# A change to a kernel

A Trainium2 kernel in Tile. Each change is traced through the code before it is run; then its result is given, and at the end why.

## The reference

~~~python
import jax, jax.numpy as jnp
from jax import lax
import numpy as np
D_MODEL = 1024
BATCH = 1
SEQ = 2048
DEPTH = 1
CHUNK = 64
N_MIXERS = 2
CONV_WIDTH = 3
N_HEADS = 16
HEAD_DIM = D_MODEL // N_HEADS
LEFT_CHUNKS = 8
BAND = (LEFT_CHUNKS + 1) * CHUNK
MAX_REL_DIST = 256
N_REL = 2 * MAX_REL_DIST + 1
D_FF = (((8 * D_MODEL + 2) // 3 + 255) // 256) * 256
N_CONV_LAYERS = (DEPTH + N_MIXERS - 1) // N_MIXERS
N_ATTN_LAYERS = DEPTH // N_MIXERS
N_ADA = 6
RMS_EPS = 1e-6
NEG_INF = -1e30
kernel_name = "hybrid_conv_chunkattn_sandwich_adaln"
def rms_norm(x, g):
    xf = x.astype(jnp.float32)
    y = xf * lax.rsqrt(jnp.mean(xf * xf, axis=-1, keepdims=True) + RMS_EPS)
    return (y * g.astype(jnp.float32)).astype(x.dtype)
def modulate(h, shift, scale):
    return h * (1.0 + scale[:, None, :]) + shift[:, None, :]
def short_conv_mixer(h, w_in, w_conv, w_out):
    d = h.shape[-1]
    bcv = h @ w_in
    gate_b, gate_c, v = jnp.split(bcv, 3, axis=-1)
    u = gate_c * v
    conv = lax.conv_general_dilated(
        u, w_conv[:, None, :].astype(u.dtype),
        window_strides=(1,), padding=[(CONV_WIDTH - 1, 0)],
        dimension_numbers=("NWC", "WIO", "NWC"), feature_group_count=d)
    return (gate_b * conv) @ w_out
def _rel_bias_index():
    qi = np.arange(CHUNK)[:, None]
    kj = np.arange(BAND)[None, :]
    dist = qi + LEFT_CHUNKS * CHUNK - kj
    return (np.clip(dist, -MAX_REL_DIST, MAX_REL_DIST) + MAX_REL_DIST).astype(np.int32)
def chunked_rel_attention(h, w_qkv, rel_bias, w_out):
    b, s, d = h.shape
    n_chunks = s // CHUNK
    qkv = (h @ w_qkv).reshape(b, s, 3, N_HEADS, HEAD_DIM)
    q = qkv[:, :, 0] * (HEAD_DIM ** -0.5)
    k = qkv[:, :, 1]
    v = qkv[:, :, 2]
    pad = ((0, 0), (LEFT_CHUNKS * CHUNK, 0), (0, 0), (0, 0))
    k_pad = jnp.pad(k, pad)
    v_pad = jnp.pad(v, pad)
    q_chunks = q.reshape(b, n_chunks, CHUNK, N_HEADS, HEAD_DIM).transpose(1, 0, 2, 3, 4)
    bias = rel_bias.astype(jnp.float32)[:, jnp.asarray(_rel_bias_index())]
    key_slot = jnp.arange(BAND)
    def one_chunk(args):
        n, qc = args
        kb = lax.dynamic_slice_in_dim(k_pad, n * CHUNK, BAND, axis=1)
        vb = lax.dynamic_slice_in_dim(v_pad, n * CHUNK, BAND, axis=1)
        scores = jnp.einsum("bqhd,bkhd->bhqk", qc, kb).astype(jnp.float32) + bias[None]
        valid = key_slot >= (LEFT_CHUNKS - n) * CHUNK
        scores = jnp.where(valid[None, None, None, :], scores, NEG_INF)
        p = jax.nn.softmax(scores, axis=-1).astype(vb.dtype)
        return jnp.einsum("bhqk,bkhd->bqhd", p, vb)
    out = lax.map(one_chunk, (jnp.arange(n_chunks, dtype=jnp.int32), q_chunks))
    out = out.transpose(1, 0, 2, 3, 4).reshape(b, s, d)
    return out @ w_out
def swiglu(h, w_gate_up, w_down):
    g, u = jnp.split(h @ w_gate_up, 2, axis=-1)
    return (jax.nn.silu(g) * u) @ w_down
def setup_inputs(seed: int = 0) -> dict:
    key = jax.random.key(seed)
    ks = jax.random.split(key, 14)
    f32 = jnp.float32
    sd = D_MODEL ** -0.5
    x = jax.random.normal(ks[0], (BATCH, SEQ, D_MODEL), f32)
    c = jax.random.normal(ks[1], (BATCH, D_MODEL), f32)
    ada_w = jax.random.normal(ks[2], (DEPTH, D_MODEL, N_ADA * D_MODEL), f32) * (0.5 * sd)
    ada_b = jax.random.normal(ks[3], (DEPTH, N_ADA * D_MODEL), f32) * 0.02
    norm_gains = 1.0 + 0.02 * jax.random.normal(ks[4], (DEPTH, 4, D_MODEL), f32)
    conv_w_in = jax.random.normal(ks[5], (N_CONV_LAYERS, D_MODEL, 3 * D_MODEL), f32) * sd
    conv_w = jax.random.normal(ks[6], (N_CONV_LAYERS, CONV_WIDTH, D_MODEL), f32) * (CONV_WIDTH ** -0.5)
    conv_w_out = jax.random.normal(ks[7], (N_CONV_LAYERS, D_MODEL, D_MODEL), f32) * sd
    attn_w_qkv = jax.random.normal(ks[8], (N_ATTN_LAYERS, D_MODEL, 3 * D_MODEL), f32) * sd
    attn_rel_bias = jax.random.normal(ks[9], (N_ATTN_LAYERS, N_HEADS, N_REL), f32) * 0.1
    attn_w_out = jax.random.normal(ks[10], (N_ATTN_LAYERS, D_MODEL, D_MODEL), f32) * sd
    ffn_w_gate_up = jax.random.normal(ks[11], (DEPTH, D_MODEL, 2 * D_FF), f32) * sd
    ffn_w_down = jax.random.normal(ks[12], (DEPTH, D_FF, D_MODEL), f32) * (D_FF ** -0.5)
    return {"x": x, "c": c, "ada_w": ada_w, "ada_b": ada_b, "norm_gains": norm_gains,
            "conv_w_in": conv_w_in, "conv_w": conv_w, "conv_w_out": conv_w_out,
            "attn_w_qkv": attn_w_qkv, "attn_rel_bias": attn_rel_bias, "attn_w_out": attn_w_out,
            "ffn_w_gate_up": ffn_w_gate_up, "ffn_w_down": ffn_w_down}
def reference(x, c, ada_w, ada_b, norm_gains, conv_w_in, conv_w, conv_w_out,
              attn_w_qkv, attn_rel_bias, attn_w_out, ffn_w_gate_up, ffn_w_down):
    c_act = jax.nn.silu(c)
    for i in range(DEPTH):
        mod = c_act @ ada_w[i] + ada_b[i]
        sh_m, sc_m, g_m, sh_f, sc_f, g_f = jnp.split(mod, N_ADA, axis=-1)
        h = modulate(rms_norm(x, norm_gains[i, 0]), sh_m, sc_m)
        j = i // N_MIXERS
        if i % N_MIXERS == 0:
            h = short_conv_mixer(h, conv_w_in[j], conv_w[j], conv_w_out[j])
        else:
            h = chunked_rel_attention(h, attn_w_qkv[j], attn_rel_bias[j], attn_w_out[j])
        x = x + g_m[:, None, :] * rms_norm(h, norm_gains[i, 1])
        h = modulate(rms_norm(x, norm_gains[i, 2]), sh_f, sc_f)
        h = swiglu(h, ffn_w_gate_up[i], ffn_w_down[i])
        x = x + g_f[:, None, :] * rms_norm(h, norm_gains[i, 3])
    return x
_drawn_inputs = setup_inputs
def setup_inputs(seed=0):
    import zlib
    import numpy as np
    out = dict(_drawn_inputs(seed))
    spreads = {}
    factors = {'norm_gains': 3.769}
    for name, (base, spread) in spreads.items():
        noise = np.random.default_rng([zlib.crc32(name.encode()), seed]).standard_normal(out[name].shape)
        drawn = base * np.exp(spread * noise) if base else spread * noise
        out[name] = __import__('jax').numpy.asarray(drawn.astype(out[name].dtype))
    for name, factor in factors.items():
        out[name] = (out[name] * factor).astype(out[name].dtype)
    return out
~~~

## The kernel

This version passes the check below. Parts that the changes do not touch are left out, as marked.

~~~python
from contextlib import ExitStack
from functools import partial
import numpy as np
import concourse.bass as bass
import concourse.tile as tile
from concourse import mybir
from concourse._compat import with_exitstack
F32 = mybir.dt.float32
F32R = mybir.dt.float32r
AF = mybir.ActivationFunctionType
ALU = mybir.AluOpType
P = 128
D = 1024
T = 2048
FF = 2816
KD = D // P
NF = FF // P
FH = NF // 2
EPS = 1e-6
CH = 512
NU = 2
KQ = FH // 2
QW = KQ * 2 * P
PARTS = ((0, 512), (512, 1024), (1024, QW))
LEAD = 3
UNSPLIT = {"P5": "c"}
EARLY = 5
# ... lines 28 to 34 stand in the diff
LEAD_TURN = ("P1", "P2", "P7", "P6", "P5", "P3", "P4")
STEP_TURN = ("P1", "P2", "P6", "P5", "P3", "P7", "P4")
INNER_TURN = ("P1", "P7", "P6", "P4", "P5", "P2", "P3")
EARLY_TURN = ("P1", "P2", "P6", "P7", "P5", "P4", "P3")
FIRST_OF = {"P1": "11", "P7": "22", "P6": "21", "P3": "12"}
SECOND_OF = {"P2": "11", "P5": "22", "P4": "21"}
LAST_OF = {"P2": "11", "P5": "22", "P4": "21", "P3": "12"}
PLAIN = {"P2": 0, "P3": 0, "P7": 1, "P4": 1}
RAW_BLOCK = {"P1": 0, "P2": 3, "P3": 2}
@with_exitstack
def hybrid_conv_layer(
    ctx: ExitStack,
    tc: tile.TileContext,
    x: bass.AP,
    xt_d: bass.AP,
    vec: bass.AP,
    eye: bass.AP,
    ada1: bass.AP,
    ada: bass.AP,
    c_row: bass.AP,
    w_in: bass.AP,
    w_out: bass.AP,
    w_gu: bass.AP,
    w_down: bass.AP,
    w_rest: bass.AP,
    out: bass.AP,
):
    nc = tc.nc
    class Engine:
        def __init__(self, engine):
            self.engine = engine
        def __getattr__(self, op):
            f = getattr(self.engine, op)
            def emit(*args, **kwargs):
                return tc.keep_in_program_order(f(*args, **kwargs))
            return emit
    V, A, PE, G, SP = map(Engine, (nc.vector, nc.scalar, nc.tensor, nc.gpsimd, nc.sync))
    const = ctx.enter_context(tc.tile_pool(name="const", bufs=1))
    bigs, pairs, raws, sb = (ctx.enter_context(tc.tile_pool(name=n, bufs=1)) for n in ("bigs", "pairs", "raws", "sb"))
    dram = ctx.enter_context(tc.tile_pool(name="dram", bufs=1, space=bass.MemoryType.DRAM))
    ps = ctx.enter_context(tc.tile_pool(name="ps", bufs=1, space=bass.MemoryType.PSUM))
    def big(name, dt=F32):
        return bigs.tile([P, 4, CH], dt, tag="big", bufs=NBIG, name=name)
    def raw(name):
        return raws.tile([P, CH], F32, tag="raw", bufs=NRAW, name=name)
    def pair(name):
        return pairs.tile([P, 2, CH], F32, tag="wp", bufs=NWP, name=name)
    def tmp(name):
        return sb.tile([P, CH + 2], F32, tag="tmp", bufs=NTMP, name=name)
    def small(n, name):
        return sb.tile([P, n], F32, tag="small", bufs=16, name=name)
    def bank(name):
        return ps.tile([P, CH], F32, tag="mm", bufs=8, name=name)
    now = [0]
    waiting = []
    def later(slots, f):
        waiting.append((now[0] + slots, len(waiting), f))
    def run(gen):
        def step():
            n = next(gen, None)
            if n is not None:
                later(n, step)
        step()
    def due():
        while True:
            ready = [w for w in waiting if w[0] <= now[0]]
            if not ready:
                return
            for w in sorted(ready, key=lambda w: w[:2]):
                waiting.remove(w)
                w[2]()
    def spare_bank():
        s = slots[min(int(now[0]), len(slots) - 1)]
        return s.ph.kind in ("in", "gu") or s.op not in ("P1", "P2")
    vt = const.tile([P, 112 + 24], F32, name="vt")[:, :112]
    A.dma_start(vt, vec)
    ident = const.tile([P, P], F32, name="ident")
    c_half = [tmp(f"c1_{h}")[:, :CH] for h in range(2)]
    for h in range(2):
        A.dma_start(c_half[h], c_row[:, h * CH : (h + 1) * CH].to_broadcast((P, CH)))
# ... lines 115 to 134 left out
    def mods_later(ms, pace):
        s2 = {(m, h): sb.tile([P, KD], F32, tag="ms", bufs=4, name=f"ms{m}_{h}") for m in ms for h in range(2)}
        for h in range(2):
# ... lines 138 to 148 left out
            yield pace
            load(1)
            yield pace
            A.activation(row, row, AF.Silu)
            load(2)
            yield pace
            for i, (m, n) in enumerate(todo):
# ... lines 156 to 158 left out
                yield pace
# ... lines 160 to 174 left out
    def root(v, name):
        q = sb.tile([P, 4], F32, tag="q", bufs=8, name=name + "q")
        G.tensor_tensor(q, v, mhalf, ALU.pow)
# ... lines 178 to 196 left out
    def spread_later(q, name, put, lag=4):
        dg = diagonal(q, name)
        yield lag
        put(spread(dg, name))
    def keep_row(q, name):
        row = scratch([CH], name + "w")
        later(8, lambda: A.dma_start(row.rearrange("(p t) -> p t", t=4), q))
# ... lines 204 to 234 left out
        v = small(4, name + "v")
        V.tensor_tensor(v, s[0], s[1], ALU.add)
        V.tensor_scalar(v, v, EPS, None, ALU.add)
        yield 1
        q = yield from root(v, name)
        yield 1
        yield from spread_later(q, name, put, 6)
    def scratch(shape, name):
        return dram.tile(shape, F32, name=name)
    ops = ("A11", "A12", "A22", "S1", "S2", "S3", "S4")
    y_d = [{o: scratch([P, 4, CH], f"y{u}{o}") for o in ops} for u in range(NU)]
    act_d = [{o: scratch([P, FH, CH], f"act{u}{o}") for o in ops} for u in range(NU)]
    z_d = [[scratch([P, KD, CH], f"z{u}{c}") for c in range(2)] for u in range(NU)]
    x1_d = [[scratch([P, KD, CH], f"x1{u}{c}") for c in range(2)] for u in range(NU)]
    inner_d = {o: {i: scratch([P, KQ, CH], f"f{o}{i}") for i in ("S1", "S2", "S3", "S4")} for o in ops}
    weights = {"in": w_in, "out": w_out, "gu": w_gu, "down": w_down}
    kept = {}
    def width(kind, grp):
        return CH
    def load_block(kind, grp, b):
        n = width(kind, grp)
        t = raw(f"{kind}{grp}b{b}")
        SP.dma_start(t[:, :n], weights[kind][grp, b][:, :n])
        return t[:, :n]
    class Blocks:
        NEEDS = {"P1": ("11",), "P2": ("21",), "P7": ("12", "22"), "P6": ("12", "22", "11+")}
        AFTER = {"P5": ("P2", "P6")}
        FROM = {"11": 0, "12": 1, "22": 2, "21": 3, "11+": 0}
        def __init__(self, kind, grp):
            self.kind, self.grp, self.b, self.split, self.summed = kind, grp, {}, {}, set()
        def load(self, op):
            for i in self.NEEDS.get(op, ()):
                if i not in self.b:
                    self.b[i] = load_block(self.kind, self.grp, self.FROM[i])
        def sum(self, op):
            b = self.b
            if op in ("P7", "P6") and "T3" not in self.summed:
                self.summed.add("T3")
                V.tensor_tensor(b["12"], b["22"], b["12"], ALU.subtract)
            if op == "P6":
                V.tensor_tensor(b["11+"], b["12"], b["11+"], ALU.add)
            if op == "P5":
                V.tensor_tensor(b["21"], b["21"], b["11+"], ALU.subtract)
                V.tensor_tensor(b["11+"], b["22"], b["11+"], ALU.subtract)
        def operand(self, op):
            return self.b[{"P1": "11", "P2": "21", "P3": "22", "P4": "21", "P5": "11+", "P6": "11+", "P7": "12"}[op]]
    class Between(Blocks):
        TURN = ("P1", "P3", "P5", "P2", "P7", "P6", "P4")
        NEEDS = {"P1": ("11",), "P3": ("22",), "P5": ("12",), "P2": ("21",)}
        AFTER = {"P5": ("P1",), "P6": ("P5",), "P4": ("P2",)}
        def sum(self, op):
            b = self.b
            if op == "P5":
                V.tensor_tensor(b["11"], b["12"], b["11"], ALU.subtract)
            elif op == "P7":
                V.tensor_tensor(b["12"], b["22"], b["12"], ALU.subtract)
            elif op == "P6":
                V.tensor_tensor(b["11"], b["22"], b["11"], ALU.subtract)
            elif op == "P4":
                V.tensor_tensor(b["21"], b["21"], b["11"], ALU.subtract)
        def operand(self, op):
            return self.b[{"P1": "11", "P3": "22", "P5": "11", "P2": "21", "P7": "12", "P6": "11", "P4": "21"}[op]]
    class Single:
        AFTER = {}
        def __init__(self, kind, grp, cols):
            self.kind, self.grp, self.cols = kind, grp, cols
        def load(self, op):
            self.t = raw(f"{self.kind}{self.grp}{op}")[:, : self.cols.stop - self.cols.start]
            if op in ("P1", "P2", "P3"):
                src = weights[self.kind][self.grp, {"P1": 0, "P2": 3, "P3": 2}[op]]
            else:
                src = kept[self.kind, self.grp, op]
            SP.dma_start(self.t, src[:, self.cols])
        def sum(self, op):
            pass
        def operand(self, op):
            return self.t
    def block_sums(pace, E, load, n, store):
        b11, b12 = load(0), load(1)
        yield pace
        b22 = load(2)
        yield pace
        E.tensor_tensor(b11[:, :n], b12[:, :n], b11[:, :n], ALU.subtract)
        later(3, partial(store, "P5", b11))
        b21 = load(3)
        yield pace
        E.tensor_tensor(b12[:, :n], b22[:, :n], b12[:, :n], ALU.subtract)
        later(3, partial(store, "P7", b12))
        yield pace
        E.tensor_tensor(b22[:, :n], b22[:, :n], b11[:, :n], ALU.subtract)
        later(3, partial(store, "P6", b22))
        yield pace
        E.tensor_tensor(b21[:, :n], b21[:, :n], b22[:, :n], ALU.subtract)
        later(3, partial(store, "P4", b21))
        yield pace
    def sums_later(kind, grps, pace):
        for grp in grps:
            for op in ("P5", "P7", "P6", "P4"):
                kept[kind, grp, op] = scratch([P, CH], f"k{kind}{grp}{op}")
            store = lambda op, t, grp=grp: A.dma_start(kept[kind, grp, op], t)
            yield from block_sums(pace, G, partial(load_block, kind, grp), CH, store)
    outer_w = {op: [w_down[b, v] for v in range(4)] + [w_rest[b]] for op, b in RAW_BLOCK.items()}
    inner_w, rest_w = {}, {}
    def from_hbm(src, name):
        t = raw(name)
        SP.dma_start(t[:, : src.shape[-1]], src)
        return t
    def outer_sums(pace, E):
        for op in ("P5", "P7", "P6", "P4"):
            outer_w[op] = [scratch([P, QW], f"kdown{op}{v}") for v in range(4)] + [scratch([P, CH], f"kdown{op}r")]
        for v in range(5):
            for c0, c1 in PARTS if v < 4 else ((0, CH),):
                part = lambda t, c0=c0, c1=c1: t[:, c0:c1]
                src = [w_down[b, v] if v < 4 else w_rest[b] for b in range(4)]
                load = lambda b, src=src, part=part, v=v: from_hbm(part(src[b]), f"down{v}b{b}")
                store = lambda op, t, part=part, v=v, n=c1 - c0: A.dma_start(part(outer_w[op][v]), t[:, :n])
                yield from block_sums(pace, E, load, c1 - c0, store)
    def inner_sums(op, c0, c1, pace, E):
        src = outer_w[op]
        load = lambda v: from_hbm(src[v][:, c0:c1], f"downq{op}{v}")
        store = lambda o, t: A.dma_start(inner_w[op, o][:, c0:c1], t[:, : c1 - c0])
        yield from block_sums(pace, E, load, c1 - c0, store)
    def inner_rest(op, E):
        t = from_hbm(outer_w[op][4], f"downr{op}")
        rest_w[op] = scratch([P, 2 * P], f"rdown{op}")
        yield 3
        E.tensor_tensor(t[:, : 2 * P], t[:, : 2 * P], t[:, 2 * P :], ALU.subtract)
        yield 3
        A.dma_start(rest_w[op], t[:, : 2 * P])
    def all_inner_sums(op, first, every, pace, E):
        for o in ("P5", "P7", "P6", "P4"):
            inner_w[op, o] = scratch([P, QW], f"qdown{op}{o}")
        for n, (c0, c1) in enumerate(PARTS):
            schedule(first + n * every, lambda c0=c0, c1=c1: run(inner_sums(op, c0, c1, pace, E)))
        schedule(first + len(PARTS) * every - 1, lambda: run(inner_rest(op, E)))
    def feature_sums(o, m, pace, E):
        def load(u, k):
            t = raw(f"x{o}{u}{k}")
            SP.dma_start(t, act_d[u][o][:, k, :])
            return t
        def store(i, t):
            A.dma_start(inner_d[o][i][:, m, :], t)
        x21, x22 = load(1, m), load(1, KQ + m)
        yield pace
        x11 = load(0, m)
        yield pace
        E.tensor_tensor(x22, x21, x22, ALU.add)
        later(3, partial(store, "S1", x22))
        x12 = load(0, KQ + m)
        yield pace
        E.tensor_tensor(x21, x11, x21, ALU.subtract)
        later(3, partial(store, "S3", x21))
        yield pace
        E.tensor_tensor(x11, x22, x11, ALU.subtract)
        later(3, partial(store, "S2", x11))
        yield pace
        E.tensor_tensor(x12, x12, x11, ALU.subtract)
        later(3, partial(store, "S4", x12))
    class Piece:
        AFTER = {}
        def __init__(self, op, i, part):
            self.op, self.i, self.part, self.split = op, i, part, {}
            self.n = 4 * P if part < 2 or i in PLAIN else 2 * P
        def load(self, _):
            op, i = self.op, self.i
            c0, c1 = PARTS[self.part]
            src = outer_w[op][RAW_BLOCK[i]] if i in RAW_BLOCK else inner_w[op, i]
            self.t = raw(f"down{op}{i}")
            SP.dma_start(self.t[:, : c1 - c0], src[:, c0:c1])
            if self.n > c1 - c0:
                rest = rest_w[op] if i == "P4" else outer_w[op][4][:, : 2 * P] if i == "P2" else outer_w[op][4][:, 2 * P :]
                SP.dma_start(self.t[:, c1 - c0 : self.n], rest)
        def sum(self, op):
            pass
        def operand(self, op):
            return self.t[:, : self.n]
    class Weight:
        def __init__(self, kind, grp, op, of, keep=False, ks=None, whole_words=False):
            self.whole_words = whole_words
            self.kind, self.grp, self.op, self.of, self.keep = kind, grp, op, of, keep
            self.key = (kind, grp, op)
            self.n = of.n if kind == "down" else CH
            if ks:
                self.n = len(ks) * P
                self.of = Single(kind, grp, slice(ks[0] * P, (ks[-1] + 1) * P))
            elif of:
                of.split[op] = self
        def whole(self):
            if self.of is None:
                self.w = pair(f"{self.kind}{self.grp}{self.op}k")
                SP.dma_start(self.w[:, :, : self.n], kept[self.key][:, :, : self.n])
        def blocks(self):
            if self.of:
                self.of.load(self.op)
        def sums(self):
            if self.of:
                for op in self.of.AFTER.get(self.op, ()):
                    advance("low", self.of.split[op].place)
                self.of.sum(self.op)
        def high(self):
            if self.of:
                self.t = self.of.operand(self.op)
                if self.whole_words:
                    return
                self.w = pair(f"{self.kind}{self.grp}{self.op}")
                A.copy(self.w[:, 0, : self.n].bitcast(F32R), self.t)
        def low(self):
            if self.of and not self.whole_words:
                w, n = self.w, self.n
                V.tensor_tensor(w[:, 1, :n].bitcast(F32R), self.t, w[:, 0, :n], ALU.subtract)
                if self.keep:
                    kept[self.key] = scratch([P, 2, CH], f"k{self.kind}{self.grp}{self.op}")
                    E, lag = (SP, 1) if self.kind == "gu" else (A, 2)
                    later(lag, lambda: E.dma_start(kept[self.key][:, :, :n], w[:, :, :n]))
    class Phase:
        def __init__(self, kind, u):
            self.kind, self.u, self.name = kind, u, f"{kind}{u}"
            self.A = {}
            if kind == "in":
                turn = ((0,), (1,), (2,), (3,)) if u == 0 else ((1,), (0, 2), (3,))
                self.groups = [(f, j) for js in turn for f in "cCb" for j in js]
            elif kind == "gu":
                self.groups = [("g", f + FH * i) for f in range(FH) for i in range(2)]
            else:
                self.groups = [("z", i) for i in range(4)]
            self.state = [Group(self, n, *g) for n, g in enumerate(self.groups)] if kind != "down" else []
    class Slot:
        def __init__(self, ph, n, op, sub=0):
            self.ph, self.n, self.op, self.sub = ph, n, op, sub
            self.g = ph.state[n]
            self.key, self.ks, subs = 0, range(4), 1
            if ph.kind == "out" and op in ("P1", "P2"):
                self.ks, subs = (range(3), range(3, 4))[sub], 2
            self.first, self.last = sub == 0, sub == subs - 1
            if ph.kind == "in":
                self.grp = 3 * self.g.i + "cCb".index(self.g.what)
            else:
                self.grp = n
    class Step:
        def __init__(self, ph, op, i, part):
            self.ph, self.op, self.i, self.part, self.n = ph, op, i, part, -1
            units = [(k, g) for k in range(KQ) for g in range(2)][4 * part : 4 * part + 4]
            if part == 2 and i in PLAIN:
                units += [(KQ, g) for g in range(2)]
            self.units = units
    def resident(ph):
        early = EARLY if ph.name == "in0" else LEAD
        s = [Slot(ph, n, op) for op in LEAD_TURN for n in range(early if op in ("P1", "P2") else LEAD)]
        for n in range(LEAD, len(ph.groups)):
# ... lines 484 to 487 left out
            s += [Slot(ph, n, "P6"), Slot(ph, n, "P7")]
            if n > LEAD:
                s.append(Slot(ph, n - 1, "P4"))
            s.append(Slot(ph, n, "P5"))
        return s + [Slot(ph, n, "P3"), Slot(ph, n, "P4")]
# ... lines 493 to 498 left out
    class Group:
# ... lines 500 to 519 left out
        def after(self, op):
# ... lines 521 to 526 left out
            elif op == "P6":
                self.c21 = self.dst("21")
                A.copy(self.c21, self.pa)
            elif op == "P5":
                self.c22 = self.dst("22")
                A.copy(self.c22, self.pa)
            elif op == "P4":
# ... lines 534 to 538 left out
            if op in ("P5", "P7") and {"P5", "P7"} <= self.done:
# ... lines 540 to 559 left out
        def taps(self, u, j, pos):
# ... lines 561 to 568 left out
            lag = 2.5 if self.n < LEAD else 1.5
            later(lag, lambda: A.activation(t, u[:, 2:], AF.Copy, scale=w(2)))
            later(lag + (0.5 if self.n < LEAD else 1), rest)
        def ready_b(self, c):
            if self.n < LEAD:
                later(3, partial(self.gated, c))
            else:
                self.gated(c)
        def gated(self, c):
# ... lines 578 to 588 left out
            if c == "12":
                for op, pos in ("A11", 0), ("A12", 2):
                    if own:
                        later(0.5, partial(own[op][0], t[:, pos, :]))
                        later(1, partial(own[op][1], t[:, pos, :]))
                    else:
                        later(1, partial(store_operands, y_d[ph.u], self.i, (op, t[:, pos, :])))
            self.done.add("gated" + c)
            if {"gated12", "gated21"} <= self.done:
                run(sums(t, y_d[ph.u], self.i, f"{self.name}s", own))
        def ready_g(self, c):
            if c in ("11", "21"):
                t = self.c11 if c == "11" else self.c21
                later(2 if c == "11" else 1.5, lambda: A.activation(t, t, AF.Silu))
            elif c == "12":
                V.tensor_tensor(self.act(0), self.pa, self.c11, ALU.mult)
            if c == "21":
                later(2.5, self.last_g)
        def last_g(self):
            ph, k = self.ph, self.i % FH
            V.tensor_tensor(self.act(1), self.c21, self.c22, ALU.mult)
            if self.i >= FH:
                place = k if k == FH - 1 else k // 2 + KQ * (k % 2)
                later(1, partial(store_operands, act_d[ph.u], place, ("A11", ph.y[k][:, 0, :]), ("A12", ph.y[k][:, 2, :])))
                run(sums(ph.y[k], act_d[ph.u], place, f"{self.name}s"))
# ... lines 614 to 624 left out
    def add_square(acc, key, z, name, E=G, lag=1, in_turn=True):
# ... lines 626 to 633 left out
        else:
            sq = tmp(name)
            square(sq)
            later(lag, lambda: E.tensor_tensor(acc[key][:, :CH], acc[key][:, :CH], sq[:, :CH], ALU.add))
# ... lines 638 to 641 left out
    def sums(t, d, k, name, own=None):
        s1, s2, s4 = (tmp(f"{name}{i}")[:, :CH] for i in (1, 2, 4))
        store = partial(store_operands, d, k)
        yield 1
        V.tensor_tensor(s1, t[:, 1, :], t[:, 3, :], ALU.add)
        later(3 if own else 0, partial(store, ("A22", t[:, 3, :])))
        yield 1
        V.tensor_tensor(s2, s1, t[:, 0, :], ALU.subtract)
        G.tensor_tensor(t[:, 1, :], t[:, 0, :], t[:, 1, :], ALU.subtract)
        if own:
            own["S1"][0](s1)
            later(2, partial(own["S1"][1], s1))
        else:
            store(("S1", s1))
        yield 1
        G.tensor_tensor(s4, t[:, 2, :], s2, ALU.subtract)
        if own:
            own["S2"][0](s2)
            later(1, partial(own["S2"][1], s2))
        else:
            store(("S2", s2))
        yield 1
        store(("S3", t[:, 1, :]))
        yield 1
        store(("S4", s4))
# ... lines 667 to 678 left out
    class Features:
# ... lines 680 to 697 left out
        SOURCE = {"A11": "a", "A12": "b", "S3": "e", "S2": "a", "S1": "c", "S4": "b", "A22": "d"}
# ... lines 699 to 712 left out
        def s3(self):
            self.t["e"] = big(f"{self.ph.name}e")
            self.upper("S3", less=("a", "c"))
# ... lines 716 to 719 left out
    def normalized(f, at, early):
        for op, off, step in (
# ... lines 722 to 728 left out
            ("P7", -11, partial(f.load, "c")), ("P7", -8, partial(f.scale, "c")), ("P7", -7, partial(f.shift, "c")),
            ("P7", -6, f.s3), ("P7", -5, partial(f.lower, "S3", (0, 1))), ("P7", -4, partial(f.lower, "S3", (2, 3))),
            ("P6", -12, partial(f.load, "d")), ("P6", -7, partial(f.scale, "d")), ("P6", -6, partial(f.shift, "d")),
            ("P6", -5, f.s1), ("P6", -4, partial(f.upper, "S2", less=("c", "a"))),
            ("P6", -4, partial(f.lower, "S2", (0, 1))), ("P6", -3, partial(f.lower, "S2", (2, 3))),
            ("P5", -6, partial(f.high, "S1")), ("P5", -5, partial(f.low, "S1")),
            ("P3", -8, f.s4), ("P3", -6, partial(f.high, "S4")), ("P3", -5, partial(f.low, "S4")),
            ("P4", -7, partial(f.high, "A22")), ("P4", -6, partial(f.low, "A22")),
        ):
            at(op, off - early, step)
    def loaded(ph, slots, first):
        d = y_d[ph.u]
        tiles = {}
        for n, s in enumerate(slots):
            if s.n == 0:
                op = FEATURES[s.op]
# ... lines 745 to 761 left out
                if op in ("A11", "A12", "S1", "S2"):
                    if s.sub == 0:
# ... lines 764 to 774 left out
                        ahead = 8 if op in ("S1", "S2") else 6
                        schedule(first + n - ahead, partial(load, k=k))
                        schedule(first + n - ahead + 3, partial(upper, k))
                        schedule(first + n - ahead + 4, partial(lower, k=k))
                    continue
                schedule(first + n - 6, load)
                schedule(first + n - 4, upper)
                schedule(first + n - 3, lower)
    def streamed(ph, steps, first):
        tiles, of = [], {}
        ph.at = of
        for n, s in enumerate(steps):
            for k, g in s.units:
                if g == 0 and k < KQ:
                    tiles.append((n, s.op, s.i, k))
            if s.units[-1][0] == KQ and (s.op, "rest", PLAIN[s.i]) not in of:
                rest(ph, s.op, PLAIN[s.i], first + n)
        for j in range(0, len(tiles), 4):
# ... lines 793 to 796 left out
            def load(four=four, t=t, j=j):
                t[0] = big(f"down0x{j}")
                x = 0
                while x < len(four):
                    _, op, i, k = four[x]
                    m = sum(four[y][1:3] == (op, i) for y in range(x, len(four)))
                    o = FEATURES[op]
                    if i in ("P1", "P2", "P4"):
                        src = act_d[i == "P4"][o][:, (0 if i == "P1" else KQ) + k :][:, :m, :]
                    else:
                        src = inner_d[o][FEATURES[i]][:, k : k + m, :]
# ... lines 808 to 816 left out
            sums = any(op == "P1" and i in ("P5", "P6", "P7") and k == KQ - 1 for _, op, i, k in four)
            ready = 4 if sums else -X_LOAD
            schedule(first + max(n - X_LOAD, ready), load)
            schedule(first + max(n - X_HIGH, ready + 1), upper)
            schedule(first + max(n - X_LOW, ready + 2), lower)
    def rest(ph, op, u, at):
        t = {}
        ph.at[op, "rest", u] = t, 0
        def load():
# ... lines 826 to 828 left out
            SP.dma_start(t[0], act_d[u][FEATURES[op]][:, FH - 1 :, :])
# ... lines 830 to 835 left out
        schedule(at - 6, load)
        schedule(at - 4, upper)
        schedule(at - 3, lower)
# ... lines 839 to 852 left out
    def schedule(slot, f):
        events.setdefault(max(slot, 0), []).append(f)
# ... lines 855 to 901 left out
    def after_out(ph, tok):
# ... lines 903 to 920 left out
        for k in range(KD):
# ... lines 922 to 926 left out
            later(2, partial(add_square, acc, 0, xt, f"nq{u}{tok}{k}"))
            later(3, partial(A.dma_start, x1_d[u][tok][:, k, :], xt))
# ... lines 929 to 932 left out
    def after_down(ph, u, tok):
# ... lines 934 to 953 left out
        for k in range(KD):
# ... lines 955 to 959 left out
            later(0.5 if tok else 1, partial(A.dma_start, out_tile(u, tok, k), xt))
# ... lines 961 to 971 left out
    def last_half(ph):
# ... lines 973 to 994 left out
        for k in LAST_TURN:
# ... lines 996 to 1001 left out
            else:
                (G if k in ON_POOL else V).tensor_tensor(xt, xt, z, ALU.add)
# ... lines 1004 to 1010 left out
    def inner_products(ph):
# ... lines 1012 to 1019 left out
        def done(u, tok, k):
# ... lines 1021 to 1028 left out
            else:
                add_square(ph.acc, (u, tok), t, f"down0q{u}{tok}{k}", V if tok and k < 4 else G, 0.5 if tok else 1, not tok)
                if (u, tok) == LAST:
                    later(1, scaled_z)
                    if n == KD - 1:
                        later(1.5, partial(all_but_one, ph))
            if n == KD:
                run(after_down(ph, u, tok))
        def evict(op, i, g):
# ... lines 1038 to 1040 left out
            to, base = {"P1": ("U", None), "P2": ("C11", "U"), "P6": ("U", "U"), "P5": ("C22", "U"),
                        "P3": ("C12", "C22"), "P4": ("U", "U"), "P7": ("U", "U")}[op]
            dst = tile_of(to, u, n)
            if op == "P7" and u:
# ... lines 1045 to 1055 left out
            else:
                V.tensor_tensor(dst, t, tile_of(base, u, n) if base and i in FIRST_OF else dst, ALU.add)
                if op == "P7":
                    c22 = tile_of("C22", u, n)
                    V.tensor_tensor(c22, t, c22, ALU.add)
            if LAST_OF.get(i) == c and op in ("P2", "P3", "P7", "P4"):
                tok, up = {"P2": (0, 0), "P3": (0, 1), "P7": (1, 1), "P4": (1, 0)}[op]
                done(u, tok, n + 4 * up)
        def product(s, only=None):
            op, i = s.op, s.i
            kind = {"P2": "pb", "P7": "pd", "P4": "pd"}.get(i, "pa")
            if (op, i) not in ph.bank:
                if i in ("P1", "P2", "P7"):
                    ph.bank[op, kind] = [bank(f"down0P{op}{kind}_{g}") for g in range(2)]
                ph.bank[op, i] = ph.bank[op, kind]
            final = (KQ if i in PLAIN else KQ - 1)
            for x, (k, g) in enumerate(s.units):
# ... lines 1073 to 1075 left out
                t, j = ph.at[op, i, k] if k < KQ else ph.at[op, "rest", PLAIN[i]]
# ... lines 1077 to 1079 left out
                PE.matmul(acc, wh, hi, start=k == 0 and i in ("P1", "P2", "P7"), stop=False, skip_group_check=True)
# ... lines 1081 to 1085 left out
    for ph in phases:
# ... lines 1087 to 1095 left out
        def tile_ready(tok, n, zt, ph=ph):
            later(1, partial(SP.dma_start, z_d[ph.u][tok][:, n, :], zt))
        def half_ready(tok, ph=ph):
            run(after_out(ph, tok))
# ... lines 1100 to 1102 left out
    def start():
# ... lines 1104 to 1291 left out
        follow(5, range(1))
        advance("low", 8)
        follow(6, range(1))
        products(7, range(4), range(1))
        for k in range(4):
            shift("c", k)
        advance("low", 9)
        products(8, range(4), range(1))
        follow(7, range(1))
        products(9, range(4), range(1))
        f.t["e"] = big(f"{ph.name}e")
        def e(k):
            V.tensor_tensor(f.t["e"][:, k, :], f.t["a"][:, k, :], f.t["c"][:, k, :], ALU.subtract)
            upper("S3", k)
        e(0)
        advance("high", 10)
        e(1)
        follow(8, range(1))
        advance("low", 10)
        lower("S3", 0)
        advance("high", 11)
        advance("low", 11)
        follow(9, range(1))
        lower("S3", 1)
        e(2)
        advance("high", 12)
        e(3)
        advance("low", 12)
        lower("S3", 2)
        lower("S3", 3)
        products(10, range(2))
        products(10, range(2, 4))
        passed(10)
        for k in range(4):
            mult("d", k)
            shift("d", k)
        advance("sums", 15)
        advance("high", 15)
        for k in range(4):
            V.tensor_tensor(f.t["a"][:, k, :], f.t["d"][:, k, :], f.t["e"][:, k, :], ALU.subtract)
            upper("S2", k)
            if k:
                advance("low", 12 + k)
                lower("S2", k - 1)
        lower("S2", 3)
        follow(10)
        ph.whole = {op: f.t[key] for op, key in UNSPLIT.items()}
        for k in range(4):
            V.tensor_tensor(f.t["c"][:, k, :], f.t["c"][:, k, :], f.t["d"][:, k, :], ALU.add)
            if k:
                advance("sums", 15 + k)
        advance("high", 18)
        f.s4()
        for i, step in ((15, partial(f.high, "S4")), (16, partial(f.low, "S4")),
                        (17, partial(f.high, "A22")), (18, partial(f.low, "A22")),
                        (22, partial(f.high, "S1")), (23, partial(f.low, "S1"))):
            schedule(i, step)
    for ph in phases[1:]:
        f = first[ph.name]
        if ph.kind in ("out", "down"):
            (loaded if ph.kind == "out" else streamed)(ph, own[ph.name], f)
            continue
        turn = {}
        for i, s in enumerate(slots):
            if s.ph is ph and s.n == 0 and s.op not in turn:
                turn[s.op] = i
        def at(op, off, fn, turn=turn):
            schedule(turn[op] + off, fn)
        if ph.kind == "in":
            rb_in = {}
            for tok in range(2):
                g = ph.u * 2 + tok
                schedule(f - 69 + 26 * tok, lambda g=g, tok=tok: run(norm_of_rows(g, f"r{g}", partial(put, rb_in, tok))))
            normalized(Features(ph, from_xt(ph.u), rb_in, 0), at, 0)
        else:
            rb = {}
            src = lambda t, tok, kk, u=ph.u: SP.dma_start(t, x1_d[u][tok][:, kk * 4 : kk * 4 + 4, :])
            for tok, op in ((0, "P1"), (1, "P7")):
                go = lambda u=ph.u, tok=tok, rb=rb: run(repeat_later(rb1[u, tok], f"h{u}{tok}", partial(put, rb, tok)))
                at(op, -18 - 2 * ph.u, go)
# ... lines 1372 to 1383 stand in the diff
    schedule(gu1 + 4, lambda: run(mods_later((5,), 1.25)))
    schedule(len(slots) - 2, lambda: before_last(phases[-1]))
    def multiply(s, ks=None, follow=True):
        g, op = s.g, s.op
        ks = ks or s.ks
        if s.first and op in ("P1", "P2", "P7") and ks[0] == 0:
            t = bank(f"{s.ph.name}{op}_{s.n}")
            setattr(g, {"P1": "pa", "P2": "pb", "P7": "pd"}[op], t)
        acc = {"P2": "pb", "P7": "pd", "P4": "pd"}.get(op, "pa")
        acc = getattr(g, acc)
        if s.w.whole_words:
            for k in ks:
                PE.matmul(acc, s.w.t[:, k * P : (k + 1) * P], s.ph.whole[op][:, k, :], start=False,
                          stop=k == s.ks[-1], skip_group_check=True)
            if follow:
                g.after(op)
            return
        hi, lo = s.ph.A[FEATURES[op], s.key]
        begin = s.first and op in ("P1", "P2", "P7")
        last = s.last and ks[-1] == s.ks[-1]
        for k in ks:
            c = slice((k - s.ks[0]) * P, (k - s.ks[0] + 1) * P)
            wh, wl = s.w.w[:, 0, c].bitcast(F32R), s.w.w[:, 1, c].bitcast(F32R)
            PE.matmul(acc, wh, hi[:, k, :], start=begin and k == 0, stop=False, skip_group_check=True)
            PE.matmul(acc, wl, hi[:, k, :], start=False, stop=False, skip_group_check=True)
            PE.matmul(acc, wh, lo[:, k, :], start=False, stop=last and k == ks[-1], skip_group_check=True)
        if last and follow:
            g.after(op)
    start()
    for i, s in enumerate(slots):
        if i < 3 * LEAD + 2 * (EARLY - LEAD):
            continue
        now[0] = i
        supply(i)
        for f in events.pop(i, []):
            f()
        due()
        if i >= len(slots) - 3:
            a, b, c = slots[-3:]
            for x, g in (((a, 0), (b, 0)), ((c, 0), (a, 1)), ((b, 1), (c, 1)))[i - len(slots) + 3]:
                s.ph.product(x, g)
        elif s.ph.last:
            s.ph.product(s)
        else:
            multiply(s)
        now[0] = i + 0.5
        due()
    while waiting:
        now[0] += 1
        due()
def kernel(x, c, ada_w, ada_b, norm_gains, conv_w_in, conv_w, conv_w_out,
           attn_w_qkv, attn_rel_bias, attn_w_out, ffn_w_gate_up, ffn_w_down):
    import concourse.bacc as bacc
    from concourse.bass_utils import run_bass_kernel_spmd
    cont = np.ascontiguousarray
    asn = np.asarray
    def blocks(w, pairs):
        w = asn(w)
        half = w.shape[0] // 2
        r = np.zeros((len(pairs), 4, P, CH), np.float32)
        for n, (c1, c2) in enumerate(pairs):
            for b, (h, c) in enumerate(((0, c1), (0, c2), (1, c2), (1, c1))):
                t = w[h * half : (h + 1) * half, c * P : (c + 1) * P]
                r[n, b] = t.reshape(4, P, P).transpose(1, 0, 2).reshape(P, CH)
        return r
    QUADS = ((0, 0), (0, 1), (1, 1), (1, 0))
    wd = asn(ffn_w_down)[0].reshape(2, FH, P, 2, 4, P)
    quads, rest = np.zeros((4, 4, P, QW), np.float32), np.zeros((4, P, CH), np.float32)
    for b, (h, up) in enumerate(QUADS):
        for v, (kh, gh) in enumerate(QUADS):
            t = wd[h, kh : 2 * KQ : 2, :, up, 2 * gh : 2 * gh + 2, :]
            quads[b, v] = t.transpose(1, 0, 2, 3).reshape(P, QW)
        rest[b] = wd[h, FH - 1, :, up].reshape(P, CH)
    aw = asn(ada_w)[0]
    in_pairs = [p for j in range(4) for p in ((8 + j, 16 + j), (12 + j, 20 + j), (j, 4 + j))]
    gu_pairs = [(f + FH * i, NF + f + FH * i) for f in range(FH) for i in range(2)]
    arrays = {
        "x_d": cont(asn(x)[0]),
        "xt_d": cont(asn(x)[0].reshape(T // CH, CH, 2, 4, P).transpose(0, 2, 4, 3, 1)).reshape(T // CH, 2, P, 4 * CH),
        "vec_d": cont(np.concatenate([
# ... lines 1464 to 1483 left out
~~~

## The check

Each version is built for the chip and then run in the instruction-level simulator with its race detector on. The run must end, and the outputs must be finite and agree with the reference within bounds. A version can fail by a data race, a semaphore race, a deadlock, NaN or inf, wrong values, a read of memory that it has not written, or a refusal by the build. The simulator fills memory that was never written with NaN and refuses most reads of bytes that still belong to an earlier tile. Tile gives a tile its slot at its first write; tiles of one tag take their slots in the order in which the code first writes them, while other ready work may be reordered; a deadlock over slots is found when the kernel is built. The race detector takes semaphore waits and drains, with what follows from them, as order. Queue order serves between TensorE's matmuls and transposes, except in the row-tile case below; on another engine it does not order a compute instruction's write after an earlier compute instruction's read, whatever the distance. It also counts as data races, when nothing orders them, two engines on one PSUM bank and 32-partition quadrant, reads included; two matmuls from different row tiles of one tiling mode into one bank and quadrant; and two Pool instructions in which different Q7 cores both read or both write the same 16 partitions, the cores being counted from each operand's start partition. A wait on an engine's compute instruction covers its earlier compute instructions. Most reads of SBUF or PSUM bytes last written under another tensor's name are refused, padding included.

## Change 1, to the kernel above

~~~diff
--- before.py
+++ after.py
@@ -28,7 +28,8 @@
 WHOLE, BLOCKS, SUMS, HIGH, LOW = 5, 9, 7, 5, 4
 X_LOAD, X_HIGH, X_LOW = 6, 4, 3
 GU1_EARLY = 0
-INNER_AT, INNER_EVERY = (20, 40, 150, 170, 60, 190, 210), 6
+INNER_AT = (60, 90, 142, 157, 120, 172, 187)
+INNER_EVERY = (10, 10, 5, 5, 8, 5, 5)
 NBIG, NWP, NRAW, NTMP, NRB = 17, 7, 16, 10, 2
 VB, VG, VW, VC = 0, 48, 80, 104
 FEATURES = {"P1": "A11", "P2": "A12", "P3": "S4", "P4": "A22", "P5": "S1", "P6": "S2", "P7": "S3"}
@@ -1372,12 +1373,12 @@
             normalized(Features(ph, src, rb, 1), at, GU1_EARLY * ph.u)
     schedule(24, lambda: run(sums_later("out", range(4), 2)))
     gu0, gu1, down = (first[n] for n in ("gu0", "gu1", "down0"))
-    schedule(gu0 + 64, lambda: run(outer_sums(1.0, G)))
+    schedule(gu0 + 30, lambda: run(outer_sums(1.6, V)))
     for n, op in enumerate(STEP_TURN):
-        all_inner_sums(op, gu0 + INNER_AT[n], INNER_EVERY, 1.5, V)
+        all_inner_sums(op, gu0 + INNER_AT[n], INNER_EVERY[n], 1.5, V)
     for m in range(KQ):
         for n, op in enumerate(STEP_TURN):
-            schedule(gu1 + 28 * (m + 1) + 10 + 4 * n, lambda op=op, m=m: run(feature_sums(FEATURES[op], m, 1.0, V)))
+            schedule(gu1 + 28 * (m + 1) + 10 + (4 if m < KQ - 1 else 10) * n, lambda op=op, m=m: run(feature_sums(FEATURES[op], m, 1.0, V)))
     schedule(first["out0"] - 2, lambda: run(mods_later((3,), 1.25)))
     schedule(first["out0"] - 23, lambda: run(mods_later((2,), 1.0)))
     schedule(first["in1"] + 60, lambda: run(mods_later((4,), 1.25)))
~~~

### Trace

1. The diff, hunk by hunk.
   - `INNER_AT` and `INNER_EVERY`: new start slots per op in `STEP_TURN` order (P1 60, P2 90, P6 142, P5 157, P3 120, P7 172, P4 187), with spacing now a tuple. They drive reads of DRAM `outer_w`, "raw" slots and DRAM `inner_w`/`rest_w`.
   - `outer_sums`: start moves from gu0+64 to gu0+30, pace from 1.0 to 1.6, engine from Pool to Vector. It touches "raw" tiles and DRAM `kdown*`.
   - `INNER_EVERY[n]`: indexing only.
   - `feature_sums`: for m = 4 the step between ops goes from 4 to 10. It touches `act_d`, `inner_d` and "raw".

2. Types and legality. `all_inner_sums` takes `every` as an integer; `first + n * every` is an integer, so `events.pop(i)` finds each entry. Vector takes two SBUF fp32 inputs starting at partition 0, as Pool did, and no PSUM is touched. Both tuples have seven entries. This closes at once.

3. Length of one `block_sums`. It loads v=0 and v=1 and has six `yield pace`. With t its start: P5 is formed after two yields, P7 after three, P6 after four, P4 after five. Each store is emitted by `later(3, ...)`, three slots after its sum. `outer_sums` runs 4·3+1 = 13 blocks (`PARTS` has three entries; KQ = 11 // 2 = 5, QW = 1280).
   At the nominal 1.6 a block is 9.6 slots. Block 9 (v=3, part 0) would start at gu0+116.4, and its P6 store would come at gu0+125.8.

4. Is 1.6 the real pace? `later` records `now[0] + slots`, and `due` runs entries with `w[0] <= now[0]`. The printed main loop sets `now[0] = i` and `now[0] = i + 0.5`, nothing finer. A start at gu0+30 asks for 31.6; at 31.5 it is not ready, at 32 it is. The next request is 32+1.6 = 33.6, run at 34. The fraction is lost on every yield, so the effective pace is 2.0. Step 3's figures are therefore corrected: a block takes 12 slots and 13 blocks take 156, ending at gu0+186.
   The old pace 1.0 lost nothing: 64+78 = 142, before the old P6 start at 150.

5. Stores of `outer_w["P6"]`, using start 30+12·b, sum at +8 and store at +11:
   - first block (v=0, part 0): start 30, store 41.
   - middle, block 6 (v=2, part 0): start 102, store 113.
   - block 9 (v=3, part 0): start 138, sum 146, store 149.
   - block 10 (v=3, part 1): store 161.
   - block 11 (v=3, part 2): store 173.
   - block 12 (rest): start 174, store 185.

6. Reads by `inner_sums("P6")`, pace 1.5, which is a multiple of one half and so exact. Part 0 starts at gu0+142: loads v=0 and v=1 at 142, v=2 at 143.5, v=3 at 145. Does each follow its store? Stores for v=0, 1, 2 part 0 come at 41, 77 and 113, so those three are covered. The fourth is not: `from_hbm(src[v][:, c0:c1], ...)` with v=3 is emitted at 145, while the first `A.dma_start(part(outer_w[op][v]), ...)` into that tile is emitted at 149.
   `kdownP63` is its own `scratch` tile, and no other printed line writes it. At that point it has no earlier write from which Tile could derive a dependency; the later store becomes at best a write after this read.

7. Is it only one tile? Part 1 starts at 147 and reads v=3 at 150, against store 161. Part 2 starts at 152 and reads at 155, against 173. `inner_rest("P6")` runs at 142+15−1 = 156 and reads `outer_w["P6"][4]`, stored at 185. P5 starts at 157: its part 2 at 167 reads v=3 at 170, and the P5 store of block 11 (start 162, sum +4, store +7) is at 169, so that one is covered. Its rest load at 171 precedes block 12's store at 181. Several reads miss.

8. Raw inputs P1, P2 and P3 read `w_down`, filled from outside, so their earlier starts need no store.

9. `feature_sums` m=4: starts are gu1+150+10n, the last at gu1+210. With 22 groups of seven slots, gu is 154 long, and each down op has 7·3 = 21 steps if ordered by op. Op n is consumed from about gu1+154+21n, so 10n falls further ahead with each n, and n=0 is unchanged. The step ordering lines are left out, but no fault shows.

10. "raw" pressure: outer blocks now overlap P1, P2 and P3 inner blocks and, from 142, two or three P6 blocks at spacing 5. NRAW is 16. The weight loads' exact positions (`supply`) are left out, so a slot cycle can be neither shown nor excluded.

11. Weighing: the certain fault is the read of `kdownP63` at gu0+145, four slots ahead of its first write in program order. It does not depend on schedule. A slot deadlock is only possible. Wrong values or NaN would follow from the same read but later. The forecast is a read of memory never written.

Verdict before the run: it reads memory that it has not written, or goes out of bounds (chance of passing: 5 in 100).

### Result

The version produced NaN or inf.

~~~text
NonfiniteError: kdownP63_6684 has 65536 nan elements, 100%
~~~

## Trying a fix

Step 6 found it: `kdownP63` is `outer_w["P6"][3]`, and 65536 is 128 × 512, part 0, all unwritten. The line `outer_sums(1.6, V)` set it off, rounded to 2.0 (step 4). A repair needs every store first; pace 1.5 is exact and keeps all the new starts.

~~~diff
--- before.py
+++ after.py
@@ -1374,5 +1374,5 @@
     schedule(24, lambda: run(sums_later("out", range(4), 2)))
     gu0, gu1, down = (first[n] for n in ("gu0", "gu1", "down0"))
-    schedule(gu0 + 30, lambda: run(outer_sums(1.6, V)))
+    schedule(gu0 + 30, lambda: run(outer_sums(1.5, V)))
     for n, op in enumerate(STEP_TURN):
         all_inner_sums(op, gu0 + INNER_AT[n], INNER_EVERY[n], 1.5, V)
~~~

Blocks now start at gu0+30+9·b, with the P6 store at +9. Stores into `kdownP63` come at 120, 129 and 138, before reads at 145, 150 and 155; the rest is stored at 147 and read at 156. P5, P7 and P4 read later still. Denser "raw" use might reach 16 slots, but the last outer block again starts at 138, as block 9 did in a version that built. Left-out consumers remain a small risk. Chance of passing: 85 in 100.

The patched version passed the check.

The run confirms the order of stores and reads in the check; the patched version was not run on a chip. The patch cures the fault: each store of `outer_w` now precedes its reads, and no start of the change moves. It gives up only the nominal 1.6. The `feature_sums` line passed with it, not alone. The paces 1.25 of `mods_later` round up in the same way, to 1.5; no fault shows there.

## Why change 1 failed

The rule is from the code and the check: a read emitted before the first write of the scratch bytes it reads has no write to depend on, and unwritten memory holds NaN. The base kernel was protected by pace 1.0: start gu0+64, last P6 store at gu0+143, P6 read from gu0+150. By the code's order a chip would likewise read stale DRAM as weights (not run).

The trace in hindsight. Step 4 decided it, with "The fraction is lost on every yield", and step 6 put the read ahead of its store. Steps 5 and 7 recount correctly: four P6 reads and the P5 rest read (171 against 181) come too early.

One false step: 11, "Wrong values or NaN would follow from the same read but later"; the check reported the NaN on the tile read itself, not a refused unwritten read. Step 9's consumption order was conditional on left-out lines, and step 10 left the slot doubt open. The NaN result rules out a build deadlock in the failing version, and the pass rules one out in the patched version.

To carry over. When a change retimes a writer or a reader of a scratch tile, compare, for each part of the tile, the slot of its first store with that of its first read. Where the scheduler ticks in half slots, first round each yield up to the next tick.
